# A change to a kernel

A Trainium2 kernel in raw Bass. Each change is traced through the code before it is run; then its result is given, and at the end why.

## The inputs

From the reference program:

~~~python
D_MODEL = 1024
BATCH = 1
SEQ = 256
DEPTH = 1
DEC_BATCH = 8
DEC_SEQ = 4
PAST_LEN = 1024
PAGE_SIZE = 128
NSA_HEADS = 8
NSA_KV_HEADS = 2
NSA_GROUP = NSA_HEADS // NSA_KV_HEADS
NSA_DH = 64
CMP_BLOCK = 32
CMP_STRIDE = 16
CMP_HIDDEN = 128
SLC_BLOCK = 64
SLC_TOPK = 16
WINDOW = 512
Q_BLOCK = 128
HG_HEADS = 4
HG_DK = 128
HG_DV = 128
HG_CHUNK = 64
N_EXPERTS = 32
TOP_K = 4
D_EXPERT = D_MODEL
SWIGLU_LIMIT = 7.0
SWIGLU_ALPHA = 1.702
EPS = 1e-6
NEG_INF = -1e30
FORCE_SCORE = 1e4
Q_W = NSA_HEADS * NSA_DH
KV_W = NSA_KV_HEADS * NSA_DH
NSA_GATE_W = 3 * NSA_HEADS
HG_QK_W = HG_HEADS * HG_DK
HG_V_W = HG_HEADS * HG_DV
SPLIT_SIZES = (Q_W, KV_W, KV_W, KV_W, KV_W, KV_W, KV_W, NSA_GATE_W, HG_QK_W, HG_QK_W, HG_V_W, HG_V_W, D_MODEL, D_MODEL)
IN_W = sum(SPLIT_SIZES)
kernel_name = 'nsa_hgrn2_gated_moe_decode_step'
~~~

The reference program's inputs, by name, type and shape:

~~~text
x_prompt: float32 [1, 256, 1024]
x_sample: float32 [8, 4, 1024]
c_prompt: float32 [1, 1024]
c_sample: float32 [8, 1024]
cache_cmp: float32 [1, 80, 128, 2, 2, 64]
cache_sel: float32 [1, 80, 128, 2, 2, 64]
state_win: float32 [1, 8, 512, 2, 2, 64]
state_hgrn: float32 [1, 8, 4, 128, 128]
page_table: int32 [8, 8]
w_ada: float32 [1, 1024, 6144]
b_ada: float32 [1, 6144]
norm_mix_pre: float32 [1, 1024]
norm_mix_post: float32 [1, 1024]
norm_ffn_pre: float32 [1, 1024]
norm_ffn_post: float32 [1, 1024]
w_in: float32 [1, 1024, 5400]
cmp_pe: float32 [1, 2, 32, 64]
cmp_w1: float32 [1, 2, 2048, 128]
cmp_w2: float32 [1, 2, 128, 64]
hg_lb_logits: float32 [2, 512]
hg_norm: float32 [1, 128]
w_branch_a: float32 [1, 512, 1024]
w_branch_b: float32 [1, 512, 1024]
w_out: float32 [1, 1024, 1024]
w_router: float32 [1, 1024, 32]
b_router: float32 [1, 32]
w_up: float32 [1, 32, 1024, 2048]
b_up: float32 [1, 32, 2048]
w_down: float32 [1, 32, 1024, 1024]
b_down: float32 [1, 32, 1024]
~~~

## The kernel

This version passes the check below. Parts that the changes do not touch are left out, as marked.

~~~python
from contextlib import ExitStack
import numpy as np
import concourse.bass as bass
from concourse import mybir
F32 = mybir.dt.float32
I32 = mybir.dt.int32
U32 = mybir.dt.uint32
ALU = mybir.AluOpType
ACT = mybir.ActivationFunctionType
AX = mybir.AxisListType.X
P = 128
D = 1024
KD = D // P
# ... lines 14 to 17 left out
G, R, DH, H = 2, 4, 64, 8
WIN = 512
NCMP = PAST // 16 - 1
# ... lines 21 to 30 left out
ROWS = (P, P, NS)
SLOT = 64
CMAX = E + (TOPK * (TP + NS) - E) // SLOT
NCHUNK = CMAX + 1
JMAX = -(-(TP + NS) // SLOT)
# ... lines 36 to 42 left out
def _put(name, a):
    t = np.zeros((P, a.shape[1]), np.float32)
    t[:a.shape[0]] = a
    CONSTS[name] = (sum(x.shape[1] for x in _cat), a.shape[1])
    _cat.append(t)
def const_table():
    _cat.clear()
    p = np.arange(P)
    _put("ident", np.eye(P))
    _put("pages", (p[:, None] == (p // 16)[None, :]) * 1.0)
    _put("p16", (p % 16)[:, None])
    _put("tri", (p[:, None] <= p[None, :]) * 1.0)
    _put("stri", (p[:, None] < p[None, :]) * 1.0)
    dist = P + p[:, None] - np.arange(2 * P)[None, :]
    _put("nd", np.where(dist >= 0, -dist, FAR))
    for i in range(2):
        dist = i * P + p[:, None] - (16 * np.arange(16)[None, :] + 31)
        _put(f"ndc{i}", np.where(dist >= 0, -dist, FAR))
    _put("rowv", np.stack([(p >= 31) * 1.0, np.ones(P)], 1))
    b32 = np.arange(NS) // TS
    same = b32[:, None] == b32[None, :]
    _put("bt32", (same & (np.arange(NS)[:, None] <= np.arange(NS)[None, :])) * 1.0)
# ... lines 65 to 70 stand in the diff
    _put("gsum", ((rb[:, None] == rb[None, :]) & (rt[:, None] == rt[None, :])) * 1.0)
    _put("slope", np.stack([2.0 ** -(g * R + rr + 1.0) for g in range(G)], 1))
    qpos = PAST + rt
    nb, nt = np.arange(NS) // TS, np.arange(NS) % TS
    new = np.where((nb[None, :] == rb[:, None]) & (nt[None, :] <= rt[:, None]),
                   -(rt[:, None] - nt[None, :]).astype(np.float64), FAR)
    _put("ndsel", np.concatenate([-(qpos[:, None] - np.arange(PAST)[None, :]), new], 1))
    d = qpos[:, None] - (PAST - WIN + np.arange(WIN)[None, :])
    _put("ndwin", np.concatenate([np.where(d < WIN, -d, FAR), new], 1))
    _put("ndcs", -(qpos[:, None] - (16 * np.arange(64)[None, :] + 31)))
    return np.concatenate(_cat, 1).astype(np.float32)
CONST = const_table()
FIRST = 2 * P + 1
STEPS = {
    "pe_step": ('idx_ps', 'sct_ps', 'peT_ps', 'prow_ps', 'pconst_ps', 'modT_ps', 'comp_ps', 'own_ps', 'own_comp', 'sq_ps', 'sgate_ps', 'imp_ps', 'lg_ps', 'cnt_ps', 'base_ps'),
    "act_step": ('silu_c', 'comp_a', 'sg_gate', 'hf_sig', 'own_a', 'lb', 'gl', 'all_out'),
# ... lines 87 to 103 left out
        before = [s for s in after_ if s in todo]
        same = [s for s in todo if s[0] == name]
# ... lines 106 to 108 left out
        tiles = max(1, int(wide))
# ... lines 110 to 146 left out
        for n, (s, (engine, us, before)) in enumerate(todo.items()):
# ... lines 148 to 150 left out
        engine, us, _ = todo.pop(s)
# ... lines 152 to 155 left out
def build(nc, A, O):
    with ExitStack() as ctx:
        arena_w = 53200
        arena = ctx.enter_context(nc.sbuf_tensor("arena", [P, arena_w], F32))
        banks = [ctx.enter_context(nc.psum_tensor(f"bank{i}", [P, 512], F32)) for i in range(8)]
        sems = {}
        def S(name):
            name = STEP_OF[name][0] if name in STEP_OF else name
            if name not in sems:
                sems[name] = ctx.enter_context(nc.semaphore(name))
            return sems[name]
        def after(eng, name):
            eng.wait_ge(S(name), STEP_OF[name][1])
# ... lines 169 to 174 left out
        def view(a, n, *shape):
            v = arena[:, a:a + n]
            if len(shape) == 2:
                v = v.rearrange("p (a b) -> p a b", b=shape[1])
            elif len(shape) == 3:
                v = v.rearrange("p (a b c) -> p a b c", b=shape[1], c=shape[2])
            elif len(shape) == 4:
                v = v.rearrange("p (a b c d) -> p a b c d", b=shape[1], c=shape[2], d=shape[3])
            return v
        ctab = take(CONST.shape[1])
        def C(name, rows=P, r0=0):
            o, w = CONSTS[name]
            return ctab[r0:r0 + rows, o:o + w]
        ident = C("ident")
        x_at = place["at"]
# ... lines 190 to 192 left out
        gate_rows = take(2 * D, 2, D)
        mod_rows_at = place["at"]
        mod_rows = take(4 * D, 2, 2, D)
        ones = take(P)
# ... lines 197 to 199 left out
        rowu = take(12).bitcast(U32)
# ... lines 201 to 203 left out
        idxu = take(NB).bitcast(U32)
# ... lines 205 to 230 left out
        rowf = tiny(12)
# ... lines 232 to 234 left out
        n_t = place["at"]
        z = take(3 * IN_W, 3, IN_W)
        free0 = place["at"]
        kvT = view(n_t, 2 * 16 * 512, 2, 16, 512)
        c9 = view(n_t, D)
        sc32 = view(n_t + D, D)
        slab0 = n_t + 2 * 16 * 512
        slabs = [view(slab0 + 4096 * i, 4096, KD, 512) for i in range(3)]
        hT = view(slab0 + 3 * 4096, KD * (TP + NS), KD, TP + NS)
        misc = slab0 + 3 * 4096 + KD * (TP + NS)
        bada = view(misc, 8 * P, 8, P)
        scT = view(misc + 8 * P, KD * 32, KD, 32)
        modT = view(misc + 8 * P + KD * 32, 4 * P, 16, 32)
        brow = view(misc + 8 * P + KD * 32 + 4 * P, P)
        pe_rows = view(misc + 9 * P + KD * 32 + 4 * P, P)
        peT = view(misc + 10 * P + KD * 32 + 4 * P, 32)
# ... lines 251 to 257 stand in the diff
        h_rows = mod.rearrange("p a b -> p (a b)")
        dram = {}
        def internal(name, shape):
            dram[name] = nc.dram_tensor(name, shape, F32, kind="Internal").ap()
            return dram[name]
        slots = internal("slots", (NCHUNK * SLOT, D))
        modd = internal("modd", (1 + NS, 4 * D))
        w_in = A["w_in"][0]
        w_ada = A["w_ada"][0]
        zc = lambda i, name, w, r=None: z[0:ROWS[i], i, OFF[name]:OFF[name] + w]
        order = {"act": 0, "dve": 0, "pool": 0}
        def link(eng, key, ins):
            order[key] += 1
            ins.then_inc(S(f"own_{key}"), 1)
            eng.wait_ge(S(f"own_{key}"), order[key])
        fr = {"at": free0}
        def ftake(n, *shape):
# ... lines 275 to 277 left out
            return view(a, n, *shape)
        NC_ALL = NB * NCMP + NCMP_P
        gate_at = x_at + 3 * D + 12 * P
        kcT = view(gate_at, 520)
        vcb = view(gate_at + 520, 9 * P, 9, P)
        w2 = view(gate_at + 520 + 9 * P, 2 * DH, 2, DH)
        w1 = view(mod_rows_at, 4 * D, 32, P)
# ... lines 285 to 287 left out
        qT = view(mod_rows_at, 4 * TP, 4, TP)
# ... lines 289 to 295 left out
        on = view(mod_rows_at + D, 2 * 512, 2, 512)
# ... lines 297 to 304 left out
        kTb = [view(mod_rows_at + D * (2 + i), D) for i in range(2)]
# ... lines 306 to 327 left out
        qep = view(mod_rows_at, 4 * NB * 36, 4, NB * 36)
        sb_ = ftake(7 * P, 7, HH, NS)
        kh_s = ftake(512)
        oh_s = view(mod_rows_at + 1280, 512, HH, DK)
        osq_s = view(mod_rows_at + 1792, 512, HH, DK)
# ... lines 333 to 336 left out
        wo = [view(wo_at + D * k, D) for k in range(KD)]
        wbr = [view(n_t + IN_W * (k // 3) + D * (k % 3), D) for k in range(6)] + [view(arena_w - D * (2 - k), D) for k in range(2)]
        mT = ftake(KD * 288, KD, 288)
        mrow = ftake(D)
        orow = ftake(D)
        fr["at"] = n_t + 3 * D
        lg = ftake(3 * E, 3, E)
        oneh = ftake(3 * 4 * E, 3, 4, E)
        mk = ftake(3 * E, 3, E)
        nchT = ftake(P)
        slotb = ftake(E)
        roww = ftake(E)
# ... lines 349 to 358 stand in the diff
        gath = view(ring_at, 12 * D, 3, 4, D)
        accr = view(n_t, D)
        sqr = view(n_t + D, D)
        cmp_rows = A["cache_cmp"][0].rearrange("n (p s) k g d -> (n p) (s k g d)", s=8)
        sel_pages = A["cache_sel"][0].rearrange("n p k g d -> n p k (g d)")
        n_pool = sel_pages.shape[0]
        def load_selected(eng, first, name):
            eng.wait_ge(S("ld_ptab"), 16)
            for b in range(NB):
# ... lines 368 to 370 left out
                to = kst_at + D * (b % 2)
                apart = vpages_at + D * b - to
                start = min(to, arena_w - 2 * apart)
                both = arena[:, start:start + 2 * apart].rearrange("p (k c) -> p k c", k=2)[:, :, to - start:to - start + D]
                both = both.rearrange("p k (n c) -> p n k c", n=NPG)
                with eng.Fori(first, first + NPG // 2) as n:
                    page = eng.value_load(ptab[0:1, bass.ds(n + b * NPG, 1)], min_val=0, max_val=n_pool - 1)
                    eng.dma_start(both[:, bass.ds(n, 1)].squeeze(1), sel_pages[bass.ds(page, 1)].squeeze(0)
# ... lines 379 to 387 left out
        def _(sp):
            sp.dma_start(ctab[:, 0:FIRST], A["const"][:, 0:FIRST]).then_inc(S("ld_const0"), 16)
            sp.dma_start(pt8[0:NPG], A["page_table"].rearrange("b n -> n b"), allow_slow_non_contiguous=True).then_inc(S("ld_pt8"), 16)
            sp.dma_start(c9[0:1], A["c_prompt"]).then_inc(S("ld_c"), 16)
            sp.dma_start(c9[1:1 + NB], A["c_sample"]).then_inc(S("ld_c"), 16)
            sp.dma_start(pe_rows[0:32].rearrange("s (v d) -> s v d", v=2), A["cmp_pe"][0].rearrange("v s d -> s v d")
                         ).then_inc(S("ld_pe"), 16)
            sp.dma_start(brow[0:16], A["b_ada"][0, 0:2 * D].rearrange("(n c) -> n c", c=P)).then_inc(S("ld_pe"), 16)
            sp.dma_start(brow[16:24], A["norm_mix_pre"][0].rearrange("(n c) -> n c", c=P)).then_inc(S("ld_pe"), 16)
            sp.dma_start(x[:, 0:2], A["x_prompt"][0].rearrange("(i p) d -> p i d", p=P)).then_inc(S("ld_x"), 16)
            sp.dma_start(x[0:NS, 2], A["x_sample"].rearrange("b t d -> (b t) d")).then_inc(S("ld_x"), 16)
            for v in range(2):
                sp.dma_start(w1[DH * v:DH * v + DH], A["cmp_w1"][0, v].rearrange("(s d) h -> d s h", d=DH)).then_inc(S("ld_w1"), 16)
            sp.dma_start(w2, A["cmp_w2"][0].rearrange("v h d -> h v d")).then_inc(S("ld_w1"), 16)
            def load_slab(i):
                what, n = SLABS[i]
                if i >= 3:
                    sp.wait_ge(S("slab_used"), i - 2)
                src = w_ada if what == "a" else w_in
# ... lines 407 to 414 stand in the diff
                src = A["b_ada"][0].rearrange("(n j c) -> j n c", j=4, c=P)[j, 4:12]
                sp.dma_start(bada[32 * j:32 * j + 32], src.unsqueeze(0).broadcast_to([32, 8, P])).then_inc(S("ld_bada"), 16)
            for i in range(3, len(SLABS)):
                load_slab(i)
                if i == 6:
                    sp.wait_ge(S("pair_ps"), 32)
                    for w, name in enumerate(("norm_mix_post", "norm_ffn_pre", "norm_ffn_post")):
                        for j in range(4):
                            src = A[name][0].rearrange("(n j c) -> j n c", j=4, c=P)[j]
                            sp.dma_start(wn[32 * j:32 * j + 32, 2 * w:2 * w + 2], src.unsqueeze(0).broadcast_to([32, 2, P])
# ... lines 425 to 437 left out
            sp.dma_start(O[7][0, :, 0:WIN - TS].rearrange("b t k g d -> b (t k g d)"),
                         A["state_win"][0, :, TS:WIN].rearrange("b t k g d -> b (t k g d)")).then_inc(S("st_kv"), 16)
            sp.wait_ge(S("own_pre"), 1)
            for b in range(NB):
                if b >= 2:
                    sp.wait_ge(S("key_ps"), b - 1)
                src = A["state_win"][0, b].rearrange("(n p) k g d -> p k n (g d)", p=P)
                sp.dma_start(kst[b % 2][:, 0:4], src[:, 0]).then_inc(S(f"ld_key{b % 2}"), 16)
                sp.dma_start(vpages[:, 4 * b:4 * b + 4], src[:, 1]).then_inc(S(f"ld_key{b % 2}"), 16)
            load_selected(sp, 0, "ld_key")
            sp.wait_ge(S("pv_ps"), 3)
            sp.dma_start(lb, A["hg_lb_logits"][0:1].broadcast_to([P, 512])).then_inc(S("ld_hg"), 16)
            sp.dma_start(oml, A["hg_lb_logits"][1:2].broadcast_to([P, 512])).then_inc(S("ld_hg"), 16)
            sp.dma_start(hgn, A["hg_norm"][0:1].broadcast_to([P, P])).then_inc(S("ld_hg"), 16)
            sp.dma_start(wr, A["w_router"][0].rearrange("(k p) e -> p k e", p=P)).then_inc(S("ld_wr"), 16)
            sp.dma_start(br, A["b_router"][0:1].broadcast_to([P, E])).then_inc(S("ld_wr"), 16)
# ... lines 454 to 460 left out
            def broadcast_rows(dst, col, name):
                sp.dma_start(dst[:, 0], modd[0:1, col:col + D].broadcast_to([P, D])).then_inc(S(name), 16)
                sp.dma_start(dst[0:NS, 1], modd[1:1 + NS, col:col + D]).then_inc(S(name), 16)
            sp.dma_start(s0, A["state_hgrn"][0].rearrange("b h k v -> k (b h) v")).then_inc(S("ld_s0"), 16)
            broadcast_rows(gate_rows, 0, "ld_gate")
            for k in range(8):
                if k < 4:
                    for g in range(G):
                        sp.dma_start(wbr[k][DH * g:DH * g + DH], A["w_branch_a"][0, DH * (R * g + k):DH * (R * g + k) + DH]
                                     ).then_inc(S("ld_wa"), 16)
                else:
                    sp.dma_start(wbr[k], A["w_branch_b"][0, P * (k - 4):P * (k - 4) + P]).then_inc(S("ld_wa"), 16)
# ... lines 473 to 476 left out
            broadcast_rows(mod_rows[:, 0], 2 * D, "ld_modr")
            broadcast_rows(mod_rows[:, 1], D, "ld_modr")
            sp.dma_start(arena[:, wo_at:wo_at + 8 * D].rearrange("p (k n) -> p k n", n=D),
                         A["w_out"][0].rearrange("(k p) n -> p k n", p=P)).then_inc(S("ld_wo"), 16)
            w_up, w_down = A["w_up"][0], A["w_down"][0]
            last_of = lambda e: sp.value_load(tab[0:1, bass.ds(e, 1)], min_val=0, max_val=CMAX - 1)
            def load_piece(e, j, q):
                pos = (12 * j + q) % 16
                if q < 8:
                    src = w_up[bass.ds(e, 1)].squeeze(0)[P * q:P * q + P]
                    dst = ring[pos]
                else:
                    src = w_down[bass.ds(e, 1)].squeeze(0)[2 * P * (q - 8):2 * P * (q - 7)].rearrange("(k p) n -> p k n", p=P)
# ... lines 490 to 498 stand in the diff
                for q in range(4 if two_back is None else 0, 12):
                    before, part = (two_back, q + 8) if q < 4 else (back, q - 4)
                    sp.wait_ge(S("piece_used"), before * 12 + (part + 1))
                    load_piece(e, j, q)
                    if q == 3:
                        load_bias(e, j)
            sp.wait_ge(S("m_rows"), 3)
            for n in range(16):
                if n == 8:
# ... lines 508 to 514 stand in the diff
            load_bias(0, 0)
            load_bias(1, 1)
            after(sp, "tab")
            for j in range(1, 4):
                load_expert(j, j, True)
# ... lines 520 to 525 stand in the diff
            sp.dma_start(O[1].rearrange("b t d -> (b t) d"), x[0:NS, 2]).then_inc(S("st_y2"), 16)
            sp.wait_ge(S("st_y2"), 32)
            sp.wait_ge(S("st_kv"), 16 * 14)
            sp.wait_ge(S("st_state"), 32)
        @block.tensor
        def _(pe):
# ... lines 532 to 534 left out
            mm(banks[6][:, 0:NB], C("pages", NPG), pt_f[0:NPG], start=True, stop=True).then_inc(S("idx_ps"), 1)
            after(pe, "silu_c")
            for k in range(KD):
                last = nc.tensor.transpose(banks[7][:, 32 * k:32 * k + 32], sc32[0:32, P * k:P * k + P], ident[0:32, 0:32])
            last.then_inc(S("sct_ps"), 1)
            pe.wait_ge(S("ld_pe"), 48)
            nc.tensor.transpose(banks[4][:, 0:32], pe_rows[0:32], ident[0:32, 0:32])
            nc.tensor.transpose(banks[4][:, 64:88], brow[0:24], ident[0:24, 0:24]).then_inc(S("peT_ps"), 1)
            def rows_to_hT(i):
                pe.wait_ge(S("h_rows"), i + 1)
                if i:
                    pe.wait_ge(S("hT"), i)
                else:
                    after(pe, "sct")
                    after(pe, "idx")
                for k in range(KD):
                    last = nc.tensor.transpose(banks[6 + k // 4][:, (k % 4) * P:(k % 4) * P + ROWS[i]],
# ... lines 552 to 563 stand in the diff
                    rows_to_hT(b - 1)
            def position_terms():
                after(pe, "peT")
                pe.wait_ge(S("hT"), 3)
                for s in range(32):
                    for v in range(2):
                        half = slice(DH * v, DH * v + DH)
                        last = mm(banks[6 + v][0:1, 0:P], peT[half, s:s + 1], w1[half, s], start=s == 0, stop=s == 31)
                last.then_inc(S("prow_ps"), 1)
                after(pe, "prow")
                for v in range(2):
                    last = mm(banks[7][:, 256 + v:257 + v], prow[0:1, v], ones[0:1, 0:1], start=True, stop=True)
                last.then_inc(S("pconst_ps"), 1)
            def convolve(g):
                for s in range(32):
                    for v in range(2):
                        half = slice(DH * v, DH * v + DH)
                        src = kvT[half, g, s % 16].rearrange("p (b c) -> p b c", c=64)[:, :, s // 16:s // 16 + NCMP]
                        last = mm(banks[2 * g + v][:, 0:NB * NCMP], w1[half, s], src, start=s == 0, stop=s == 31)
                last.then_inc(S("pre_ps"), 1)
            def modulation(i):
# ... lines 585 to 589 left out
                for k in range(KD):
                    for j in range(4):
                        last = mm(bank[32 * j:32 * j + 32, 0:P], scT[:, k], slabs[slab_at(i)][:, k, P * j:P * j + P],
                                  start=k == 0, stop=k == KD - 1)
# ... lines 594 to 603 left out
            for n in range(4):
                pe.wait_ge(S("mod_v"), n + 1)
                last = nc.tensor.transpose(banks[6][:, P * n:P * n + P], mod0[:, n], ident)
# ... lines 607 to 671 left out
            mm(banks[2][:, 0:24], C("expand", NS), sg_gate[0:NS, 2], start=True, stop=True).then_inc(S("sgate_ps"), 1)
# ... lines 673 to 682 left out
            mm(banks[5][:, 0:32], C("gsum"), imp, start=True, stop=True).then_inc(S("imp_ps"), 1)
# ... lines 684 to 879 left out
            for n in range(8):
                h, half = n // 2, n % 2
# ... lines 882 to 890 left out
            for i in range(3):
# ... lines 892 to 903 left out
                for k in range(KD):
                    last = nc.tensor.transpose(banks[4 + k // 4][:, (k % 4) * P:(k % 4) * P + ROWS[i]],
                                               mrow[0:ROWS[i], P * k:P * k + P], ident[0:ROWS[i], 0:ROWS[i]])
# ... lines 907 to 909 left out
            for i in range(3):
                t = slice(P * i, P * i + ROWS[i])
                if i:
                    pe.wait_ge(S("out_cp"), i)
                for n in range(2):
                    for k in range(KD):
                        last = mm(banks[6 + n][0:ROWS[i], :], mT[:, k, t], wo[k][:, 512 * n:512 * n + 512],
                                  start=k == 0, stop=k == KD - 1)
                last.then_inc(S("out_ps"), 1)
            for i in range(3):
# ... lines 920 to 922 left out
                for k in range(KD):
                    last = nc.tensor.transpose(banks[(0, 7)[k // 4]][:, (k % 4) * P:(k % 4) * P + ROWS[i]],
                                               h2r[0:ROWS[i], i, P * k:P * k + P], ident[0:ROWS[i], 0:ROWS[i]])
# ... lines 926 to 928 left out
            for i in range(3):
                for k in range(KD):
                    last = mm(banks[1][0:ROWS[i], E * i:E * i + E], h2T[:, k, P * i:P * i + ROWS[i]], wr[:, k],
                              start=k == 0, stop=k == KD - 1)
# ... lines 933 to 935 left out
            for i in range(3):
                r = ROWS[i]
                o = slice(E * i, E * i + E)
                mm(banks[2][0:r, o], C("stri", r)[:, 0:r], mk[0:r, i], start=True, stop=i == 0)
                for v in range(i):
                    mm(banks[2][0:r, o], ones[:, 0:r], mk[:, v], start=False, stop=v == i - 1)
            for i in range(3):
                last = mm(banks[3][0:E, 0:P], mk[0:ROWS[i], i], ones[0:ROWS[i]], start=i == 0, stop=i == 2)
            last.then_inc(S("cnt_ps"), 1)
# ... lines 945 to 990 stand in the diff
                            pe.wait_ge(S(f"ld_piece{pos}"), grp * 48 + 16 * use + 16)
                            for v in range(2):
                                f = 2 * (q - 8) + v
                                lhs = aT[:, P * (f % 4) + SLOT * (f // 4):P * (f % 4) + SLOT * (f // 4) + SLOT]
                                for s in range(2):
                                    last = mm(banks[4][SLOT * s:SLOT * s + SLOT, :], lhs,
# ... lines 997 to 999 left out
        def _(act):
# ... lines 1001 to 1004 left out
            def root_mean_square(i, seq):
                r = ROWS[i]
                act.wait_ge(S("ss"), seq + 1)
                fn(rt_[0:r, i:i + 1], ss[0:r, i:i + 1], ACT.Sqrt, bias=eps_t[0:r], scale=1.0 / D).then_inc(S("rms"), 1)
            def hT_out(i):
                act.wait_ge(S("hT_ps"), i + 1)
                for v in range(2):
                    last = nc.scalar.copy(hT[:, 4 * v:4 * v + 4, P * i:P * i + ROWS[i]],
# ... lines 1013 to 1015 left out
            for b in range(NB):
                for q in (0, 2):
                    act.wait_ge(S("pair_ps"), 4 * b + q + 1)
                    nc.scalar.copy(tokens_of(b, q, 0), groups_of(banks[q], 0))
                    nc.scalar.copy(tokens_of(b, q, 1), groups_of(banks[q], 1)).then_inc(S(f"pair_out{q}"), 1)
# ... lines 1021 to 1025 left out
            for g in range(G):
                act.wait_ge(S("pre_ps"), g + 1)
                for v in range(2):
                    fn(geT[:, v, g, 0:NB * NCMP], banks[2 * g + v][:, 0:NB * NCMP], ACT.Gelu_apprx_tanh, bias=pconst[:, v:v + 1]
                       ).then_inc(S("gelu"), 1)
            after(act, "comp_ps")
            nc.scalar.copy(kcT[:, 0:NB * NCMP], banks[7][:, 0:NB * NCMP]).then_inc(S("comp_a"), 1)
# ... lines 1033 to 1061 left out
            for v in range(2):
                fn(geT[:, v, :, NB * NCMP:NC_ALL], banks[1 + v][:, 0:2 * NCMP_P].rearrange("p (g c) -> p g c", g=G),
                   ACT.Gelu_apprx_tanh, bias=pconst[:, v:v + 1]).then_inc(S("gelu"), 1)
            after(act, "own_comp")
            nc.scalar.copy(kcT[:, NB * NCMP:NC_ALL], banks[3][:, 0:NCMP_P]).then_inc(S("own_a"), 1)
# ... lines 1067 to 1072 left out
            def probs_out(seq, n_banks, widths):
                for t in range(n_banks):
                    act.wait_ge(S("pT_ps"), seq + t + 1)
                    src = banks[6 + (seq + t) % 2][:].rearrange("p (t g r) -> p t g r", t=2, g=G)
# ... lines 1077 to 1081 left out
            def keys_out(branch, tiles):
                for b in range(NB):
# ... lines 1084 to 1087 left out
                    nc.scalar.copy(kTb[b % 2][:, 0:w], banks[6][:, 0:w]).then_inc(S("key_a"), 1)
# ... lines 1089 to 1113 left out
            def probs_T_out(u, t):
# ... lines 1115 to 1118 left out
                nc.scalar.copy(pTp[u % 2][0:n, t], banks[2][0:n, :].rearrange("p (r t) -> p r t", r=R)).then_inc(S("ppT"), 1)
# ... lines 1120 to 1139 left out
            def hgrn_inputs_out(i):
# ... lines 1141 to 1147 left out
                nc.scalar.copy(hkT, banks[6][:].rearrange("p (h t) -> p h t", h=HH)).then_inc(S("hg_cp"), 1)
# ... lines 1149 to 1157 left out
            def hgrn_keys_out(i):
                act.wait_ge(S("kh_ps"), i + 1)
                nc.scalar.copy(kh, banks[6][:]).then_inc(S("kh"), 1)
            def hgrn_result_out(i):
# ... lines 1162 to 1164 left out
                nc.scalar.copy(oh, banks[5][:].rearrange("p (h v) -> p h v", h=HH)).then_inc(S("oh_cp"), 1)
# ... lines 1166 to 1174 left out
            for n in range(3):
                last = nc.scalar.copy(sb_[:, n], banks[1 + n][:, 0:P].rearrange("p (h t) -> p h t", h=HH))
# ... lines 1177 to 1183 left out
            nc.scalar.copy(kh_s[0:NS], banks[6][0:NS, :]).then_inc(S("kh"), 1)
            act.wait_ge(S("o_ps"), 2 * HH + 1)
            nc.scalar.copy(oh_s[0:NS], banks[5][0:NS, :].rearrange("p (h v) -> p h v", h=HH)).then_inc(S("oh_cp"), 1)
            hgrn_rms(2, oh_s, osq_s)
            hgrn_out_a(2)
            for i in range(3):
                act.wait_ge(S("mT_ps"), i + 1)
                for v in range(2):
                    last = nc.scalar.copy(mT[:, 4 * v:4 * v + 4, P * i:P * i + ROWS[i]],
                                          banks[4 + v][:].rearrange("p (k t) -> p k t", k=4)[:, :, 0:ROWS[i]])
                last.then_inc(S("mT"), 1)
            for i in range(3):
# ... lines 1196 to 1199 left out
                for n in range(2):
                    last = nc.scalar.copy(orow[0:r, 512 * n:512 * n + 512], banks[6 + n][0:r, :])
                last.then_inc(S("out_cp"), 1)
                root_mean_square(i, 3 + i)
            for i in range(3):
                root_mean_square(i, 6 + i)
                act.wait_ge(S("h2T_ps"), i + 1)
                for v in range(2):
                    last = nc.scalar.copy(h2T[:, 4 * v:4 * v + 4, P * i:P * i + ROWS[i]],
                                          banks[(0, 7)[v]][:].rearrange("p (k t) -> p k t", k=4)[:, :, 0:ROWS[i]])
                last.then_inc(S("h2T"), 1)
            for i in range(3):
                r = ROWS[i]
                act.wait_ge(S("top"), i + 1)
# ... lines 1214 to 1227 stand in the diff
            act.wait_ge(S("st_yc"), n_chunks * 32)
            nc.scalar.copy(gathered, eps_t).then_inc(S("all_out"), 1)
            for i in range(3):
                root_mean_square(i, 9 + i)
        @block.vector
        def _(dve):
            V = nc.vector
# ... lines 1235 to 1240 stand in the diff
            after(dve, "idx_ps")
            dve.wait_ge(S("ld_const0"), 16)
            link(dve, "dve", V.scalar_tensor_tensor(idx_f, banks[6][:, 0:NB], 16.0, C("p16").broadcast_to([P, NB]), ALU.mult, ALU.add))
            V.tensor_copy(idxu, idx_f).then_inc(S("idx"), 1)
            after(dve, "sct_ps")
            V.tensor_copy(scT, banks[7][:, 0:KD * 32].rearrange("p (k r) -> p k r", r=32)).then_inc(S("sct"), 1)
# ... lines 1247 to 1261 left out
            for b in range(NB):
                for q in (1, 3):
                    dve.wait_ge(S("pair_ps"), 4 * b + q + 1)
# ... lines 1265 to 1280 left out
            link(dve, "dve", V.tensor_tensor(modT, fresh, biasT[:, 0:16].unsqueeze(2).broadcast_to([P, 16, 32]), ALU.add))
            shift, scale = modT[:, 0:8], modT[:, 8:16]
            link(dve, "dve", V.scalar_tensor_tensor(scale, scale, 1.0, biasT[:, 16:24].unsqueeze(2).broadcast_to([P, 8, 32]),
                                                    ALU.add, ALU.mult))
            dve.wait_ge(S("hT"), 3)
            for k in range(KD):
# ... lines 1287 to 1434 left out
            def probabilities(u):
# ... lines 1436 to 1444 left out
                V.tensor_tensor(sP[u % 2][:, :, 0:width], sP[u % 2][:, :, 0:width],
                                pr_coef[:, four].unsqueeze(2).broadcast_to([P, R, width]), ALU.mult).then_inc(S("p_probs"), 1)
            def add_output(u):
                i, branch, g = UNITS[u]
                to = on[:, i].rearrange("p (r g d) -> p g r d", r=R, g=G)[:, g]
                new = banks[3][:, 0:R * DH].rearrange("p (r d) -> p r d", r=R)
                dve.wait_ge(S("p_pv"), u + 1)
                if branch == 0:
                    V.tensor_copy(to, new).then_inc(S("on"), 1)
                else:
                    dve.wait_ge(S("on"), u - 1)
                    V.tensor_tensor(to, to, new, ALU.add).then_inc(S("on"), 1)
            dve.wait_ge(S("ld_hg"), 48)
            V.tensor_tensor(lb, lb, oml, ALU.subtract).then_inc(S("lb_d"), 1)
# ... lines 1459 to 1469 left out
            def hgrn_squares(i, src, sq):
# ... lines 1471 to 1473 left out
                V.tensor_reduce(hss[0:r, 4 * i:4 * i + 4], sq[0:r], AX, ALU.add).then_inc(S("hss"), 1)
# ... lines 1475 to 1506 left out
            def hgrn_masked(i, h):
# ... lines 1508 to 1510 left out
                V.tensor_tensor(att, banks[4][:, 0:P], C("tri"), ALU.mult).then_inc(S("att"), 1)
            def hgrn_to_end(i):
                dve.wait_ge(S("att_ps"), HH * (i + 1))
                dk = dks[0]
                V.tensor_tensor(dk[:, 0:4], bT[:, :, P - 1:P].broadcast_to([P, HH, P]), bT, ALU.subtract).then_inc(S("kd_d"), 1)
# ... lines 1516 to 1538 left out
            V.tensor_tensor(vm[0:NS], zc(2, "hi", 512).unsqueeze(1).broadcast_to([NS, NB, 512]),
                            C("bmask", NS).unsqueeze(2).broadcast_to([NS, NB, 512]), ALU.mult).then_inc(S("vm"), 1)
# ... lines 1541 to 1544 left out
            V.tensor_tensor(sb_[:, 6].rearrange("p h (b t) -> p (h b) t", t=TS), ends[:, :, TS - 1:TS].broadcast_to([P, HH * NB, TS]),
                            ends, ALU.subtract).then_inc(S("kd_d"), 1)
# ... lines 1547 to 1552 left out
            V.tensor_tensor(att_s[0:NS], banks[4][0:NS, 0:P].rearrange("p (h t) -> p h t", h=HH),
                            C("bt32", NS).unsqueeze(1).broadcast_to([NS, HH, NS]), ALU.mult).then_inc(S("att"), 1)
# ... lines 1555 to 1560 left out
            for n in range(8):
                h, half = n // 2, n % 2
# ... lines 1563 to 1578 left out
            def residual(i, src, seq, name):
# ... lines 1580 to 1584 left out
                link(dve, "dve", V.scalar_tensor_tensor(src[0:r], src[0:r], rstd[0:r, i:i + 1], gate_rows[0:r, ps], ALU.mult, ALU.mult))
                V.tensor_tensor(x[0:r, i], x[0:r, i], src[0:r], ALU.add).then_inc(S(name), 1)
            dve.wait_ge(S("ld_gate"), 32)
# ... lines 1588 to 1591 left out
            for i in range(3):
# ... lines 1593 to 1597 left out
                link(dve, "dve", V.scalar_tensor_tensor(h2r[0:r, i], x[0:r, i], rstd[0:r, i:i + 1], mod_rows[0:r, 0, ps],
                                                        ALU.mult, ALU.mult))
                V.tensor_tensor(h2r[0:r, i], h2r[0:r, i], mod_rows[0:r, 1, ps], ALU.add).then_inc(S("h2"), 1)
            after(dve, "lg_ps")
            for i in range(3):
# ... lines 1603 to 1609 left out
                for k in range(4):
                    last = V.tensor_scalar(oneh[0:r, i, k], C("iota")[0:r], idxf[0:r, k:k + 1], None, ALU.is_equal)
                link(dve, "dve", last)
                V.tensor_reduce(mk[0:r, i], oneh[0:r, i].rearrange("p k e -> p e k"), AX, ALU.add).then_inc(S("mk"), 1)
# ... lines 1614 to 1617 left out
            link(dve, "dve", V.tensor_scalar(nchT[0:E], banks[3][0:E, 0:P], float(SLOT), 1.0, ALU.is_gt, ALU.add))
            for v in range(2, JMAX):
                ins = V.scalar_tensor_tensor(nchT[0:E], banks[3][0:E, 0:P], float(SLOT * v), nchT[0:E], ALU.is_gt, ALU.add)
# ... lines 1621 to 1626 left out
            V.tensor_copy(tab[0:1, E:2 * E], banks[4][0:1, 0:E]).then_inc(S("tab"), 1)
            link(dve, "dve", V.tensor_scalar(slotb, banks[4][:, 0:E], float(SLOT), None, ALU.mult))
            for i in range(3):
                r = ROWS[i]
                link(dve, "dve", V.tensor_tensor(roww[0:r], banks[2][0:r, E * i:E * i + E], slotb[0:r], ALU.add))
                for k in range(4):
# ... lines 1633 to 1642 stand in the diff
                dve.wait_ge(S("gate"), c + 1)
                dve.wait_ge(S("up"), c + 1)
                V.scalar_tensor_tensor(up, up, 1.0, gt, ALU.add, ALU.mult).then_inc(S("prod"), 1)
                dve.wait_ge(S("prod"), c + 1)
                dve.wait_ge(S("sig"), c + 1)
                V.tensor_tensor(ac, up, sg, ALU.mult).then_inc(S("act"), 1)
                dve.wait_ge(S("aT_ps"), c + 1)
                V.tensor_copy(aT, banks[3][:]).then_inc(S("aT"), 1)
            dve.wait_ge(S("ld_gate"), 64)
            for i in range(3):
# ... lines 1653 to 1662 left out
                link(dve, "dve", V.scalar_tensor_tensor(accr[0:r], accr[0:r], rstd[0:r, i:i + 1], gate_rows[0:r, i // 2],
                                                        ALU.mult, ALU.mult))
                link(dve, "dve", V.tensor_tensor(x[0:r, i], x[0:r, i], accr[0:r], ALU.add))
                V.tensor_copy(ss[0:r, 3:4], ss[0:r, i:i + 1]).then_inc(S("y2"), 1)
        @block.gpsimd
# ... lines 1668 to 1678 stand in the diff
            for n in range(2):
                pool.wait_ge(S("zin_a"), 3 * n + 1)
                if n:
                    pool.wait_ge(S("zero_slots"), 16)
                pool.dma_start(rows[:, half * n:half * n + half], zero_t.unsqueeze(1).broadcast_to([P, half, P])
# ... lines 1684 to 1686 left out
            for j in range(4):
                at = modd.rearrange("r (n j c) -> j r n c", j=4, c=P)[j]
                pool.dma_start(at[0:1], mod[32 * j:32 * j + 1]).then_inc(S("st_mod"), 16)
                for t in range(TS):
                    pool.dma_start(at[1:1 + NS].rearrange("(b t) n c -> t b n c", t=TS)[t], mod[32 * j + 1:32 * j + 1 + NB]
# ... lines 1692 to 1710 stand in the diff
                                   ).then_inc(S("st_yc"), 16)
            after(pool, "all_out")
            for i in range(3):
                for k in range(4):
                    pool.indirect_dma_start(
                        out=gath[0:ROWS[i], i, k], out_offset=None, in_=slots,
                        in_offset=bass.IndirectOffsetOnAxis(ap=rowu[0:ROWS[i], 4 * i + k:4 * i + k + 1], axis=0)
                    ).then_inc(S(f"ld_gath{i}"), 16)
_INS = ["x_prompt", "x_sample", "c_prompt", "c_sample", "cache_cmp", "cache_sel", "state_win", "state_hgrn", "page_table",
        "w_ada", "b_ada", "norm_mix_pre", "norm_mix_post", "norm_ffn_pre", "norm_ffn_post", "w_in", "cmp_pe", "cmp_w1",
        "cmp_w2", "hg_lb_logits", "hg_norm", "w_branch_a", "w_branch_b", "w_out", "w_router", "b_router", "w_up", "b_up",
        "w_down", "b_down"]
# ... lines 1723 to 1740 left out
~~~

## The check

Each version is built for the chip and then run in the instruction-level simulator with its race detector on. The run must end, and the outputs must be finite and agree with the reference within bounds. A version can fail by a data race, a semaphore race, a deadlock, NaN or inf, wrong values, a read of memory that it has not written, or a refusal by the build. The simulator fills memory that was never written with NaN and refuses most reads of bytes that still belong to an earlier tile.

## Change 1, to the kernel above

~~~diff
--- before.py
+++ after.py
@@ -65,6 +65,8 @@
     _put("bmask", (b32[:, None] == np.arange(NB)[None, :]) * 1.0)
     _put("jp1", np.broadcast_to(np.arange(1, 17), (P, 16)))
     _put("iota", np.broadcast_to(np.arange(E), (P, E)))
+    _put("slot1", np.broadcast_to(np.arange(1, SLOT + 1), (P, SLOT)))
+    _put("chunk0", np.broadcast_to(SLOT * np.arange(NCHUNK) - 1, (P, NCHUNK)))
     rb, rr, rt = p // 16, (p // 4) % 4, p % 4
     _put("rdiag", (rr[:, None] == np.arange(4)[None, :]) * 1.0)
     _put("expand", (np.arange(NS)[:, None] == (rb * TS + rt)[None, :]) * 1.0)
@@ -251,7 +253,7 @@
         prow = view(misc + 10 * P + KD * 32 + 4 * P + 64, 2 * P, 2, P)
         raw_at = arena_w - 4096
         assert misc + 10 * P + KD * 32 + 4 * P + 64 + 2 * P <= raw_at
-        raw = [view(raw_at + 2048 * i, 2048, 8, 256) for i in range(2)]
+        raw = [view(raw_at + 2048 * i if i < 2 else slab0 + 2 * 4096 + 2048 * (i - 2), 2048, 8, 256) for i in range(4)]
         geT = view(raw_at, 4 * 520, 2, 2, 520)
         kvTo = view(raw_at + 4 * 520, 2 * 16 * 16, 2, 16, 16)
         wn = view(raw_at + 4 * 520 + 512, 6 * P, 6, P)
@@ -349,10 +351,13 @@
         scr = ftake(D)
         h2r = view(n_t, 3 * D, 3, D)
         h2T = mT
-        xrow = view(n_t, D)
-        xcT = view(n_t + D, 512, KD, SLOT)
-        gt, up, sg, ac, aT, yc = (view(n_t + D + 512 * (1 + i), 512) for i in range(6))
-        bias = view(mod_rows_at, 3 * D)
+        gt, up, sg, ac = (view(gate_at + 512 * i, 512) for i in range(4))
+        in_chunk = [view(gate_at + 12 * NCHUNK * i, 12 * NCHUNK, 12, NCHUNK) for i in range(2)]
+        aT, yc, xr = (view(x_at + 3 * D + 512 * i, 512) for i in range(3))
+        xcT = view(mod_rows_at + 3 * D, 512, KD, SLOT)
+        oneslot = view(mod_rows_at + 3 * D + 512, 3 * SLOT, 3, SLOT)
+        slot_of = view(mod_rows_at + 3 * D + 512 + 3 * SLOT, 3 * NCHUNK, 3, NCHUNK)
+        bias = view(mod_rows_at, 2 * 768)
         ring_at = fr["at"]
         assert ring_at + 16 * 2 * D <= arena_w
         ring = [view(ring_at + 2 * D * i, 2 * D) for i in range(16)]
@@ -407,8 +412,11 @@
                 w = min(512, src.shape[1] - 512 * n)
                 sp.dma_start(slabs[slab_at(i)][:, :, 0:w], src[:, 512 * n:512 * n + w].rearrange("(k p) c -> p k c", p=P)
                              ).then_inc(S(f"ld_slab{slab_at(i)}"), 16)
-            for i in range(3):
+            sp.wait_ge(S("ld_raw3"), 32)
+            for i in range(2):
                 load_slab(i)
+            sp.wait_ge(S("pair_ps"), 32)
+            load_slab(2)
             sp.dma_start(ctab[:, FIRST:], A["const"][:, FIRST:]).then_inc(S("ld_const"), 16)
             sp.dma_start(ptab[0:1], A["page_table"].rearrange("(o b) n -> o (b n)", o=1)).then_inc(S("ld_ptab"), 16)
             for j in range(4):
@@ -490,9 +498,10 @@
                     dst = ring[pos].rearrange("p (k n) -> p k n", k=2)
                 sp.dma_start(dst, src).then_inc(S(f"ld_piece{pos}"), 16)
             def load_bias(e, j):
-                at = 32 * (j % 2)
-                sp.dma_start(bias[at:at + 1, 0:2 * D], A["b_up"][0][bass.ds(e, 1)]).then_inc(S(f"ld_bias{j % 2}"), 16)
-                sp.dma_start(bias[at:at + 1, 2 * D:3 * D], A["b_down"][0][bass.ds(e, 1)]).then_inc(S(f"ld_bias{j % 2}"), 16)
+                for r in range(4):
+                    to = bias[32 * r:32 * r + 1, 768 * (j % 2):768 * (j % 2) + 768]
+                    sp.dma_start(to[:, 0:512], A["b_up"][0][bass.ds(e, 1), 512 * r:512 * r + 512]).then_inc(S(f"ld_bias{j % 2}"), 16)
+                    sp.dma_start(to[:, 512:768], A["b_down"][0][bass.ds(e, 1), 256 * r:256 * r + 256]).then_inc(S(f"ld_bias{j % 2}"), 16)
             def load_expert(e, j, first):
                 two_back = None if first and j < 2 else last_of(e + (2 * E - 2))
                 back = last_of(e + (2 * E - 1))
@@ -508,7 +517,6 @@
                     sp.wait_ge(S("out_ps"), 3)
                 if n == 12:
                     sp.wait_ge(S("y1"), 3)
-                    broadcast_rows(gate_rows, 3 * D, "ld_gate")
                     after(sp, "lg_ps")
                 load_piece(n // 12, n // 12, n % 12)
             sp.wait_ge(S("h2"), 3)
@@ -520,6 +528,8 @@
             with sp.Fori(1, E // 4) as grp:
                 for j in range(4):
                     load_expert(grp * 4 + j, j, False)
+            after(sp, "all_out")
+            broadcast_rows(gate_rows, 3 * D, "ld_gate")
             sp.wait_ge(S("y2"), 2)
             sp.dma_start(O[0][0].rearrange("(i p) d -> p i d", p=P), x[:, 0:2]).then_inc(S("st_y2"), 16)
             sp.wait_ge(S("y2"), 3)
@@ -552,12 +562,12 @@
                                                h_rows[0:ROWS[i], P * k:P * k + P], ident[0:ROWS[i], 0:ROWS[i]])
                 last.then_inc(S("hT_ps"), 1)
             for b in range(NB):
-                pe.wait_ge(S(f"ld_raw{b % 2}"), 16 * (b // 2) + 16)
+                pe.wait_ge(S(f"ld_raw{b % 4}"), 16 * (b // 4) + 16)
                 for q in range(4):
                     if b:
                         pe.wait_ge(S(f"pair_out{q}"), b)
                     for c in range(4):
-                        src = raw[b % 2][:, 4 * (q // 2) + c, P * (q % 2):P * (q % 2) + P]
+                        src = raw[b % 4][:, 4 * (q // 2) + c, P * (q % 2):P * (q % 2) + P]
                         last = nc.tensor.transpose(banks[q][:, P * c:P * c + P], src, ident)
                     last.then_inc(S("pair_ps"), 1)
                 if 1 <= b <= 3:
@@ -945,46 +955,53 @@
             after(pe, "nch")
             mm(banks[4][:, 0:E], nchT[0:E], C("stri", E)[:, 0:E], start=True, stop=True)
             mm(banks[4][:, E:2 * E], nchT[0:E], C("tri", E)[:, 0:E], start=True, stop=True).then_inc(S("base_ps"), 1)
+            def dispatch():
+                for i in range(3):
+                    for s in range(2):
+                        last = mm(banks[5][SLOT * s:SLOT * s + SLOT, :], oneslot[0:ROWS[i], i], h2r[0:ROWS[i], i, 512 * s:512 * s + 512],
+                                  start=i == 0, stop=i == 2)
+                last.then_inc(S("xr_ps"), 1)
             def chunk_T():
-                for k in range(KD):
-                    last = nc.tensor.transpose(banks[2][:, SLOT * k:SLOT * k + SLOT], xrow[0:SLOT, P * k:P * k + P],
-                                               ident[0:SLOT, 0:SLOT])
+                for k in range(4):
+                    last = nc.tensor.transpose(banks[2][:, P * k:P * k + P], xr[:, P * k:P * k + P], ident)
                 last.then_inc(S("xcT_ps"), 1)
             after(pe, "tab")
-            pe.wait_ge(S("ld_x2"), 16)
+            pe.wait_ge(S("oneslot"), 1)
+            dispatch()
+            pe.wait_ge(S("xr"), 1)
             chunk_T()
             with pe.Fori(0, E // 4) as grp:
                 for j in range(4):
                     before = pe.value_load(tab[0:1, bass.ds(grp * 4 + (E + j), 1)], min_val=0, max_val=CMAX)
                     upto = pe.value_load(tab[0:1, bass.ds(grp * 4 + j, 1)], min_val=1, max_val=CMAX)
                     with pe.Fori(before, upto) as c:
-                        at = 32 * (j % 2)
                         pe.wait_ge(S("xcT"), c + 1)
-                        pe.wait_ge(S(f"ld_bias{j % 2}"), grp * 64 + 32 * (j // 2) + 32)
-                        one = ones[at:at + 1, 0:SLOT]
-                        for part in range(2):
-                            for s in range(2):
-                                mm(banks[part][SLOT * s:SLOT * s + SLOT, :], one,
-                                   bias[at:at + 1, D * part + 512 * s:D * part + 512 * s + 512], start=True, stop=False)
+                        pe.wait_ge(S(f"ld_bias{j % 2}"), grp * 256 + 128 * (j // 2) + 128)
+                        one = lambda r: ones[32 * r:32 * r + 1, 0:SLOT]
+                        row = lambda r: bias[32 * r:32 * r + 1, 768 * (j % 2):768 * (j % 2) + 768]
+                        for r in range(4):
+                            mm(banks[r // 2][SLOT * (r % 2):SLOT * (r % 2) + SLOT, :], one(r), row(r)[:, 0:512], start=True, stop=False)
                         for q in range(8):
                             pos, use = (12 * j + q) % 16, (12 * j + q) // 16
                             pe.wait_ge(S(f"ld_piece{pos}"), grp * 48 + 16 * use + 16)
-                            if q == 7:
-                                pe.wait_ge(S("ld_x2"), c * 16 + 32)
                             for part in range(2):
                                 for s in range(2):
                                     last = mm(banks[part][SLOT * s:SLOT * s + SLOT, :], xcT[:, q],
                                               ring[pos][:, D * part + 512 * s:D * part + 512 * s + 512], start=False, stop=q == 7)
                             last.then_inc(S("piece_used"), 1)
-                        chunk_T()
+                        pe.wait_ge(S("oneslot"), c + 2)
+                        dispatch()
                         pe.wait_ge(S("act"), c + 1)
                         for k in range(4):
                             last = nc.tensor.transpose(banks[3][:, P * k:P * k + P], ac[:, P * k:P * k + P], ident)
                         last.then_inc(S("aT_ps"), 1)
                         pe.wait_ge(S("yc"), c)
-                        for s in range(2):
-                            mm(banks[4][SLOT * s:SLOT * s + SLOT, :], one, bias[at:at + 1, 2 * D + 512 * s:2 * D + 512 * s + 512],
-                               start=True, stop=False)
+                        for r in (0, 2, 1, 3):
+                            s, half = r // 2, r % 2
+                            mm(banks[4][SLOT * s:SLOT * s + SLOT, 256 * half:256 * half + 256], one(r), row(r)[:, 512:768],
+                               start=half == 0, stop=False)
+                        pe.wait_ge(S("xr"), c + 2)
+                        chunk_T()
                         pe.wait_ge(S("aT"), c + 1)
                         for q in range(8, 12):
                             pos, use = (12 * j + q) % 16, (12 * j + q) // 16
@@ -1214,14 +1231,19 @@
                 fn(wts[0:r, i], top8[0:r, 0:4], ACT.Exp, bias=negtop[0:r], accum_out=wsum[0:r]).then_inc(S("wexp"), 1)
             after(act, "tab")
             n_chunks = act.value_load(tab[0:1, E - 1:E], min_val=E, max_val=CMAX)
+            by_half = banks[2][:].rearrange("p (k s t) -> p k s t", s=2, t=SLOT)
+            xcT_half = xcT.rearrange("p (s k) t -> p k s t", s=2)
+            act.wait_ge(S("xr_ps"), 1)
+            nc.scalar.copy(xr, banks[5][:]).then_inc(S("xr"), 1)
             act.wait_ge(S("xcT_ps"), 1)
-            act.wait_ge(S("scattered"), 16 * 12)
-            nc.scalar.copy(xcT, banks[2][:].rearrange("p (k s) -> p k s", s=SLOT)).then_inc(S("xcT"), 1)
+            nc.scalar.copy(xcT_half, by_half).then_inc(S("xcT"), 1)
             with act.Fori(0, n_chunks) as c:
                 act.wait_ge(S("gate"), c + 1)
                 fn(sg, gt, ACT.Sigmoid, scale=1.702).then_inc(S("sig"), 1)
+                act.wait_ge(S("xr_ps"), c + 2)
+                nc.scalar.copy(xr, banks[5][:]).then_inc(S("xr"), 1)
                 act.wait_ge(S("xcT_ps"), c + 2)
-                nc.scalar.copy(xcT, banks[2][:].rearrange("p (k s) -> p k s", s=SLOT)).then_inc(S("xcT"), 1)
+                nc.scalar.copy(xcT_half, by_half).then_inc(S("xcT"), 1)
                 act.wait_ge(S("piece_used"), c * 12 + 12)
                 act.wait_ge(S("st_yc"), c * 32)
                 nc.scalar.copy(yc, banks[4][:]).then_inc(S("yc"), 1)
@@ -1235,6 +1257,7 @@
             V.memset(sc32[0:32], 0.0).then_inc(S("zeroed"), 1)
             V.memset(ones, 1.0)
             V.memset(eps_t, EPS)
+            V.memset(rowf, 0.0)
             V.memset(zero_t, 0.0).then_inc(S("zero_t"), 1)
             dve.wait_ge(S("ld_pt8"), 16)
             V.tensor_copy(pt_f[0:NPG], pt8[0:NPG]).then_inc(S("pt_f"), 1)
@@ -1633,10 +1656,20 @@
                     link(dve, "dve", V.tensor_tensor_reduce(oneh[0:r, i, k], oneh[0:r, i, k], roww[0:r], 1.0, 0.0, ALU.mult, ALU.add,
                                                             rowf[0:r, 4 * i + k:4 * i + k + 1]))
                 V.tensor_copy(rowu[0:r, 4 * i:4 * i + 4], rowf[0:r, 4 * i:4 * i + 4]).then_inc(S("rows"), 1)
-            dve.wait_ge(S("scattered"), 16 * 12)
+            link(dve, "dve", V.tensor_tensor(in_chunk[0], rowf.unsqueeze(2).broadcast_to([P, 12, NCHUNK]),
+                                             C("chunk0").unsqueeze(1).broadcast_to([P, 12, NCHUNK]), ALU.subtract))
+            link(dve, "dve", V.scalar_tensor_tensor(in_chunk[1], in_chunk[0], SLOT + 0.5, in_chunk[0], ALU.is_lt, ALU.mult))
+            link(dve, "dve", V.tensor_scalar(in_chunk[1], in_chunk[1], 0.0, None, ALU.max))
+            link(dve, "dve", V.tensor_reduce(slot_of, in_chunk[1].rearrange("p (i k) c -> p i c k", k=4), AX, ALU.add))
+            def one_slot(c):
+                V.tensor_tensor(oneslot, C("slot1").unsqueeze(1).broadcast_to([P, 3, SLOT]),
+                                slot_of[:, :, c].broadcast_to([P, 3, SLOT]), ALU.is_equal).then_inc(S("oneslot"), 1)
+            one_slot(slice(0, 1))
             after(dve, "tab")
             n_chunks = dve.value_load(tab[0:1, E - 1:E], min_val=E, max_val=CMAX)
             with dve.Fori(0, n_chunks) as c:
+                dve.wait_ge(S("xr_ps"), c + 1)
+                one_slot(bass.ds(c + 1, 1))
                 dve.wait_ge(S("piece_used"), c * 12 + 8)
                 V.tensor_scalar(gt, banks[0][:], 7.0, None, ALU.min).then_inc(S("gate"), 1)
                 V.tensor_scalar(up, banks[1][:], -7.0, 7.0, ALU.max, ALU.min).then_inc(S("up"), 1)
@@ -1668,11 +1701,11 @@
         def _(pool):
             after(pool, "idx")
             for b in range(NB):
-                if b >= 2:
-                    pool.wait_ge(S("pair_ps"), 4 * (b - 1))
+                if b >= 4:
+                    pool.wait_ge(S("pair_ps"), 4 * (b - 3))
                 pool.indirect_dma_start(
-                    out=raw[b % 2].rearrange("p s c -> p (s c)"), out_offset=None, in_=cmp_rows,
-                    in_offset=bass.IndirectOffsetOnAxis(ap=idxu[:, b:b + 1], axis=0)).then_inc(S(f"ld_raw{b % 2}"), 16)
+                    out=raw[b % 4].rearrange("p s c -> p (s c)"), out_offset=None, in_=cmp_rows,
+                    in_offset=bass.IndirectOffsetOnAxis(ap=idxu[:, b:b + 1], axis=0)).then_inc(S(f"ld_raw{b % 4}"), 16)
             after(pool, "zero_t")
             rows = slots.rearrange("(p a) (b c) -> p (a b) c", p=P, c=P)
             half = rows.shape[1] // 2
@@ -1692,19 +1725,10 @@
                                    ).then_inc(S("st_mod"), 16)
             pool.wait_ge(S("own_pre"), 1)
             load_selected(pool, NPG // 2, "ld_key_p")
-            for i in range(3):
-                pool.wait_ge(S("rows"), i + 1)
-                for k in range(4):
-                    pool.indirect_dma_start(
-                        out=slots, out_offset=bass.IndirectOffsetOnAxis(ap=rowu[0:ROWS[i], 4 * i + k:4 * i + k + 1], axis=0),
-                        in_=h2r[0:ROWS[i], i], in_offset=None).then_inc(S("scattered"), 16)
-            pool.wait_ge(S("scattered"), 16 * 12)
+            pool.wait_ge(S("rows"), 3)
             after(pool, "tab")
             n_chunks = pool.value_load(tab[0:1, E - 1:E], min_val=E, max_val=CMAX)
-            pool.dma_start(xrow[0:SLOT], slots[0:SLOT]).then_inc(S("ld_x2"), 16)
             with pool.Fori(0, n_chunks) as c:
-                pool.wait_ge(S("xcT_ps"), c + 1)
-                pool.dma_start(xrow[0:SLOT], slots[bass.ds(c * SLOT + SLOT, SLOT)]).then_inc(S("ld_x2"), 16)
                 pool.wait_ge(S("yc"), c + 1)
                 for s in range(2):
                     pool.dma_start(slots[bass.ds(c * SLOT, SLOT), 512 * s:512 * s + 512], yc[SLOT * s:SLOT * s + SLOT]
~~~

### Trace

1. Hunks in order.
- Constants: `slot1` (64 columns) and `chunk0` (NCHUNK columns).
- `raw`: four views; 2 and 3 lie at slab0 + 8192 and slab0 + 10240.
- Views: `gt, up, sg, ac` and `in_chunk` at `gate_at`; `aT, yc, xr` after `x`; `xcT, oneslot, slot_of` at `mod_rows_at + 3 * D`; `bias` is 1536 wide. `xrow` is gone.
- SP start: waits on `ld_raw3` and `pair_ps` before slabs.
- `load_bias`: eight DMAs at partitions 0/32/64/96. The second `ld_gate` broadcast moves behind `all_out`.
- PE: raw indices modulo 4; `dispatch` into bank 5; `chunk_T` from `xr` into bank 2; bias matmuls on four row groups.
- ACT: copies of `xr` and `xcT_half`. DVE: `rowf` memset, `in_chunk`, `slot_of`, `one_slot`.
- Pool: gathers modulo 4; scatter and chunk loads removed.

2. Sizes. With E = 32, TOPK = 4 and 288 tokens, `CMAX` = 32 + (1152-32)//64 = 49, so NCHUNK = 50 and the table grows by 64+50 = 114 floats, 456 bytes per partition. `FIRST` = 257 still covers ident, pages and p16, because the new entries come later. The `take` lines in between are left out, so the total cannot be formed. The two printed asserts shift by 114 floats; a small risk stays.

3. Raw ring. Does raw 2 or 3 meet a slab or hT? They occupy slab0+8192 to slab0+12288, exactly slab 2, and hT starts at slab0+3*4096 = slab0+12288. `load_slab(2)` follows `sp.wait_ge(S("pair_ps"), 32)`, which is PE's last raw transpose at b = 7. Gather b = 4 waits `pair_ps` 4 (b = 0 done), and b = 7 waits 16 (b = 3 done). `ld_raw3` gets b = 3 then b = 7; the second is issued after PE saw 16, so no two gathers in flight share a count. Closed by `4 * (b - 3)`.

4. Does the SP wait close a cycle? `ld_raw3` 32 needs `pair_ps` 16, so PE through b = 3, which includes rows_to_hT(0..2). Those need x, pt8, c, const0 and pe loads, all issued by SP above the wait. PE's visible waits in the pair loop are `ld_raw0` to `ld_raw3`, `h_rows`, `hT`, `sct`, `idx` and `pair_out`; none needs a slab, `ld_const` or `ld_bada`. Some DVE and ACT lines before the pair loops are left out; nothing printed closes a cycle.

5. Slot arithmetic. `in_chunk[0]` = rowf - (64c - 1). Row 70 with c = 1 gives 7, slot 6 plus one. With c = 0 it gives 71, killed by `is_lt` 64.5. With c = 2 it gives -57, killed by `max` 0. A token's four rows belong to four experts, hence four different chunks, so the sum over k never mixes slots. `rowf` for i = 2 is written only on 32 rows, but `V.memset(rowf, 0.0)` fills the rest, and `dispatch` reads only `oneslot[0:ROWS[i], i]`. Values are exact in fp32. Each DVE step from `in_chunk[0]` to `slot_of` passes through `link`, which the Trainium skill's warning on same-engine reads after writes (VectorE page) asks for. The early memset completes before later linked instructions. Padding slots get a zero column.

6. Layout. `dispatch` puts feature 512s+c on partition 64s+t of bank 5. `chunk_T` gives bank 2 column 128k+64s+t, partition p, the feature 512s+128k+p. `by_half` is "(k s t)", and `xcT_half` sends it to block 4s+k. That is the q order of the up matmuls. Closed, each output at most one 2 KiB bank.

7. Pipeline, c = 0. DVE counts `oneslot` 1, PE `xr_ps` 1, ACT `xr` 1, PE `xcT_ps` 1, ACT `xcT` 1. In the loop DVE waits `xr_ps` 1 and makes `oneslot` 2. PE runs eight up pieces, waits `oneslot` 2 and dispatches (`xr_ps` 2). DVE reads banks 0 and 1 after `piece_used` 8; ACT does `sig` before waiting `xr_ps` 2, so `act` 1 can arrive. PE then waits `xr` 2, transposes, and ACT copies `xcT` 2. A middle trip c = 20 uses 21 and 22 likewise. At c = n-1 column n ≤ 49 of `slot_of` is read, inside 50. Nobody waits in a ring.

8. Reuse in that loop. Bank 5: PE passed `xr` c+1 at the previous chunk_T. Bank 2: PE passed `xcT` c+1. `oneslot`: DVE passed `xr_ps` c+1. `xr`: ACT passed `xcT_ps` c+1. `xcT`: ACT waits `xcT_ps` c+2, incremented after the up matmuls, and the TensorE page states that matmuls complete in program order. Bank 2's earlier counts were read by DVE for `roww` before `oneslot` 1. All closed.

9. New homes. `in_chunk` ends at gate_at+1200 and overlaps gt, up and sg. DVE writes gt after the `link` wait on the `slot_of` reduce, and ACT writes sg after `gate`. `gate_rows` was last read by the first residual on DVE, linked. `bias` spans 0 to 1536 of mod_rows and is loaded after `sp.wait_ge(S("h2"), 3)`; xcT, oneslot and slot_of take 512+192+150 = 854 of the last 1024, also after h2. The 12P behind x is allocated in lines left out; `st_mod` readers and early buffers there could only be long finished. `h2r` at n_t stays intact, since xrow and its neighbours left it, and accr comes after `all_out`.

10. Bias counts: 8 × 16 = 128 per expert, two experts per parity per group = 256, matching `grp * 256 + 128 * (j // 2) + 128`. Refill at q == 3 waits for part 11 of expert e-2's last chunk, so its bias reads are over. b_up part 512r goes to bank r//2, half r%2; b_down part 256r goes to s = r//2, columns 256·(r%2). Right values. Starts 32r are legal row groups.

11. Bank 4 with `start=half == 0`, order 0, 2, 1, 3. r = 0 clears the bits of partitions 0-63 for the whole bank; r = 1 without start finds columns 256-511 clear and overwrites. Right. Are row tiles 0 and 32 writing the same bank × quadrant a collision? The PSUM page warns that different row tiles in one bank × quadrant at once raise it on the chip, and only the r = 2 matmul separates them. Nothing printed waits between them. The order avoids adjacent writes, and the up bias uses different quadrants. Whether the detector models overlap inside TensorE is not shown. This remains the main doubt; the values are right in program order.

12. Ends. `ld_gate` reaches 64 after `all_out`, when gt, up, sg and ac are no longer read: `all_out` follows all yc stores, hence every piece. DVE waits 64. SP's load loop needs only `piece_used`. `all_out` itself needs no SP action past that point. Pool waits `rows` 3 before gathering by rowu, and the removed `scattered` waits have no waiter left. `ld_x2` waits are gone too.

13. Weighing. No certain fault follows from the steps. The riskiest new access is `xr`/`xcT` double handling, closed by `pe.wait_ge(S("xr"), c + 2)` and the ACT wait on `xcT_ps`. Ranked doubts are the row-tile writes into bank 4, then unseen space and start-up lines. The forecast is a pass.

Verdict before the run: it passes the check (chance of passing: 79 in 100).

### Result

The version failed with a data race.

~~~text
PsumBankConflict: PSUM bank conflict (core 0): PE WRITE(bank4) and the earlier PE WRITE(bank4) both use PSUM bank 4, partitions 0-31, and nothing orders them: the earlier instruction is PE instruction #2301 and engine PE is only synchronized with PE instructions through #2290. PSUM collision: two Tensor Engine matmuls from different row tiles (stationary operands at SBUF partitions 0 and 32, tiling mode 32x64) write the same PSUM bank quadrant (partitions 0-63 and 0-63) without ordering. The PE array runs different row tiles of one tiling mode concurrently; on trn2 this is NRT error 1004 (PSUM_COLLISION) at 4 or more fp32 columns per matmul and silently wrong sums at 1-2 columns.
Prior Instruction I-4163 :  PE Matmult wait:S[yc]>=R[PE_PE___fori_4087_i_snap_4090] out=[dt.float32@bank4_set:[[512, 64], [1, 256]]] in=[dt.float32@arena_set+10099:[[53200, 1], [1, 256]], dt.float32@arena_set+13683:[[53200, 1], [1, 64]]] start_tensor_calc=True stop_tensor_calc=False tile_size=(32, 64) tile_position=(0, 0) 
Current Instruction I-4165 :  PE Matmult out=[dt.float32@bank4_set+256:[[512, 64], [1, 256]]] in=[dt.float32@arena_set+1712499:[[53200, 1], [1, 256]], dt.float32@arena_set+1716083:[[53200, 1], [1, 64]]] start_tensor_calc=False stop_tensor_calc=False tile_size=(32, 64) tile_position=(32, 0) 
~~~

## Trying a fix

Step 11 names it: I-4163 is its r = 0 matmul, tile_position (0, 0), and I-4165 its r = 1, (32, 0), both on bank 4, partitions 0-63. Each output half needs one row tile; widening `bias` supplies that without a stall. The up bias already obeys this.

~~~diff
--- before.py
+++ after.py
@@ -358,5 +358,5 @@
         oneslot = view(mod_rows_at + 3 * D + 512, 3 * SLOT, 3, SLOT)
         slot_of = view(mod_rows_at + 3 * D + 512 + 3 * SLOT, 3 * NCHUNK, 3, NCHUNK)
-        bias = view(mod_rows_at, 2 * 768)
+        bias = view(mod_rows_at, 2 * D)
         ring_at = fr["at"]
         assert ring_at + 16 * 2 * D <= arena_w
@@ -500,7 +500,9 @@
             def load_bias(e, j):
                 for r in range(4):
-                    to = bias[32 * r:32 * r + 1, 768 * (j % 2):768 * (j % 2) + 768]
-                    sp.dma_start(to[:, 0:512], A["b_up"][0][bass.ds(e, 1), 512 * r:512 * r + 512]).then_inc(S(f"ld_bias{j % 2}"), 16)
-                    sp.dma_start(to[:, 512:768], A["b_down"][0][bass.ds(e, 1), 256 * r:256 * r + 256]).then_inc(S(f"ld_bias{j % 2}"), 16)
+                    s, col = r // 2, D * (j % 2) + 512 + 256 * (r % 2)
+                    to = bias[32 * r:32 * r + 1, D * (j % 2):D * (j % 2) + 512]
+                    sp.dma_start(to, A["b_up"][0][bass.ds(e, 1), 512 * r:512 * r + 512]).then_inc(S(f"ld_bias{j % 2}"), 16)
+                    to = bias[32 * s:32 * s + 1, col:col + 256]
+                    sp.dma_start(to, A["b_down"][0][bass.ds(e, 1), 256 * r:256 * r + 256]).then_inc(S(f"ld_bias{j % 2}"), 16)
             def load_expert(e, j, first):
                 two_back = None if first and j < 2 else last_of(e + (2 * E - 2))
@@ -979,5 +981,5 @@
                         pe.wait_ge(S(f"ld_bias{j % 2}"), grp * 256 + 128 * (j // 2) + 128)
                         one = lambda r: ones[32 * r:32 * r + 1, 0:SLOT]
-                        row = lambda r: bias[32 * r:32 * r + 1, 768 * (j % 2):768 * (j % 2) + 768]
+                        row = lambda r: bias[32 * r:32 * r + 1, D * (j % 2):D * (j % 2) + D]
                         for r in range(4):
                             mm(banks[r // 2][SLOT * (r % 2):SLOT * (r % 2) + SLOT, :], one(r), row(r)[:, 0:512], start=True, stop=False)
@@ -997,8 +999,6 @@
                         last.then_inc(S("aT_ps"), 1)
                         pe.wait_ge(S("yc"), c)
-                        for r in (0, 2, 1, 3):
-                            s, half = r // 2, r % 2
-                            mm(banks[4][SLOT * s:SLOT * s + SLOT, 256 * half:256 * half + 256], one(r), row(r)[:, 512:768],
-                               start=half == 0, stop=False)
+                        for s in range(2):
+                            mm(banks[4][SLOT * s:SLOT * s + SLOT, :], one(s), row(s)[:, 512:D], start=True, stop=False)
                         pe.wait_ge(S("xr"), c + 2)
                         chunk_T()
~~~

Bank 4 partitions 0-63 now take their bias from row tile 0 only and 64-127 from row tile 32 only. Eight DMAs per expert remain, so the counts of 128 and 256 hold. `bias` ends at 2048, below `xcT` at 3072, in space free since `h2` reached 3. The remaining risk is a later fault that the stop hid, such as the stores into `slots`, whose wait on `zero_slots` likely stands in left-out lines. Chance of passing: 85 in 100.

The patched version passed the check.

The run confirms that no conflict on bank 4 remains in the simulator; the patched version was not run on a chip. The patch cures the fault and adds no wait. It gives up one part of the change: `b_down` is now used from two row groups, 0 and 32, instead of four. The up bias keeps all four. The remark on `zero_slots` was a guess at left-out lines, marked as likely, and no fault showed there.

## Why change 1 failed

The deciding rule is in the message and in the Trainium skill's PSUM page: different row tiles of one tiling mode may not write one bank × quadrant at once, and software must order them. Before the change both halves of a chunk's down bias came from the single partition `at`, hence one row tile, and `pe.wait_ge(S("yc"), c)` stood before the next chunk's. A chip could be harmed too: the page measures error 1004 at 4 or more fp32 columns.

The trace in hindsight. Step 11 found the pair and its rule, then left it open: "Whether the detector models overlap inside TensorE is not shown", "the values are right in program order". It let the order 0, 2, 1, 3 count in favour because it "avoids adjacent writes". The PSUM page it cited says software must synchronise such writes, and the check includes a race detector. The printed facts sufficed: starts 32r, `s = r // 2`, and no wait among the four matmuls. Program order of completion does not order row tiles, which the TensorE page shows starting about 4 ns apart.

Step 13 then ranked a collision stated by the page as a mere doubt and forecast a pass.

Step 9 closed the early buffers behind `x` with "could only be long finished", quoting no line; the runs say nothing against it, and the patched version passed with those homes unchanged.

Step 4 overcounted: `rows_to_hT(b - 1)` runs after the `pair_ps` increments of its b, so `pair_ps` 16 needs only rows_to_hT(0) and rows_to_hT(1), not rows_to_hT(2). The slip asks for more than is needed and does not change its conclusion.

To carry over. When small-K operands are spread over start partitions 0/32/64/96, list for each matmul its row tile, bank and output quadrants; two different row tiles of one tiling mode on the same bank × quadrant need a wait or an explicit drain between them, and neither disjoint columns nor, as here, a matmul of another row tile of the same mode placed between them replaces it. Taking both from one row tile, as the patch does, removes the need for that wait.
